# A change to a kernel

A Trainium2 kernel in raw Bass. Each change is traced through the code before it is run; then its result is given, and at the end why.

## The inputs

From the reference program:

~~~python
D_MODEL = 1024
BATCH = 1
SEQ = 256
DEPTH = 2
GRID_W = 64
CTX_LEN = 256
N_MIXERS = 4
HEAD_DIM = 64
ATTN_SCALE = HEAD_DIM ** -0.5
ROPE_THETA = 10000.0
NORM_EPS = 1e-6
Q_BLOCK = 128
N_MOD = 6
DA_HEADS = D_MODEL // (2 * HEAD_DIM)
NA_HEADS = D_MODEL // HEAD_DIM
NA_ROWS_MAX = 8
NA_COLS = 16
LRU_WIDTH = D_MODEL
LRU_BLOCK = 256
LRU_BLOCKS = LRU_WIDTH // LRU_BLOCK
LRU_CONV = 4
LRU_C = 8.0
GQA_Q_HEADS = D_MODEL // HEAD_DIM
GQA_KV_HEADS = GQA_Q_HEADS // 4
D_FF = 4 * D_MODEL
N_FOX = 6
N_DSA = 5
N_SB = 5
N_IDX_HEADS = 8
IDX_DIM = 64
TOPK_MAX = 256
N_MEM = 256
N_CA_HEADS = 4
CA_HEAD_DIM = 128
D_FF_2 = 2816
N_BRANCH = 3
HALF_STEP = 0.5
FGATE_BIAS_OFFSET = 3.0
FOX_W = N_FOX * HEAD_DIM
DSA_W = N_DSA * HEAD_DIM
SB_W = N_SB * HEAD_DIM
CA_W = N_CA_HEADS * CA_HEAD_DIM
IN_SPLITS = (3 * FOX_W, N_FOX, 3 * DSA_W, N_IDX_HEADS * IDX_DIM, IDX_DIM, N_IDX_HEADS, 3 * SB_W, N_BRANCH * D_MODEL)
_drawn_inputs = setup_inputs
def setup_inputs(seed=0):
    out = dict(first_inputs(seed))
    for name, value in second_inputs(seed + 1).items():
        if name != "x":
            out[name + "_2"] = value
    return out
def setup_inputs(seed=0):
    import zlib
    import numpy as np
    out = dict(_drawn_inputs(seed))
    spreads = {}
    factors = {'norm1_g': 6.374,
     'norm2_g': 3.005,
     'a_q_norm_g': 8.0,
     'a_k_norm_g': 8.0,
     'a_lambda_q1': 4.54,
     'a_lambda_k1': 5.833,
     'a_lambda_q2': 4.504,
     'a_lambda_k2': 5.464,
     'a_subln_g': 5.749,
     'b_q_norm_g': 8.0,
     'b_k_norm_g': 8.0,
     'b_rpb': 8.0,
     'ffn1_norm_2': 4.157,
     'mix_norm_2': 2.883,
     'b_fgate_2': 49.704,
     'ca_norm_2': 8.0,
     'mem_norm_2': 8.0,
     'ffn2_norm_2': 5.457,
     'final_norm_2': 7.895}
    for name, (base, spread) in spreads.items():
        noise = np.random.default_rng([zlib.crc32(name.encode()), seed]).standard_normal(out[name].shape)
        drawn = base * np.exp(spread * noise) if base else spread * noise
        out[name] = jnp.asarray(drawn.astype(out[name].dtype))
    for name, factor in factors.items():
        out[name] = (out[name] * factor).astype(out[name].dtype)
    return out
~~~

## The kernel

This version passes the check below. Parts that the changes do not touch are left out, as marked.

~~~python
import math
from contextlib import ExitStack
import numpy as np
import concourse.bass as bass
from concourse import mybir
F32 = mybir.dt.float32
F32R = mybir.dt.float32r
I32 = mybir.dt.int32
ALU = mybir.AluOpType
ACT = mybir.ActivationFunctionType
AXIS = mybir.AxisListType
P = 128
D = 1024
KT = D // P
S = 256
CTX = slice(0, S)
LAT = slice(S, 2 * S)
ALL = slice(0, 2 * S)
DEPTH = 2
HEAD = 64
GRID_W = 64
# ... lines 22 to 24 left out
MOD_BLOCKS = N_MOD * D // 256
FIRST_MOD = 2 * D // 256
LATER_MOD = DEPTH * MOD_BLOCKS - FIRST_MOD
QK_MOD = 20
EPS = 1e-6
# ... lines 30 to 33 left out
N_FOX, N_DSA, N_SB, N_IDX = 6, 5, 5, 8
TOPK = min(256, S // 4)
LAST_Q = HEAD + N_IDX
FOX_W, DSA_W, SB_W = N_FOX * HEAD, N_DSA * HEAD, N_SB * HEAD
# ... lines 38 to 46 left out
SCALE = HEAD ** -0.5
# ... lines 48 to 117 left out
class Pool:
    def __init__(self, banks, full, free):
        self.banks, self.full, self.free = banks, full, free
        self.n, self.emptied, self.where, self.otherwise = 0, 0, {}, set()
# ... lines 122 to 126 left out
    def take(self, key):
        assert key not in self.where, key
        t = self.where[key] = self.n
        self.n += 1
        at = self.following()
        self.order.append(at)
        self.left_out = 0
        self.last[at] = t
        return self.banks[at]
    def taken_by(self, key):
        return self.banks[self.order[self.where[key]]]
    def taken_at(self, key):
        return self.banks[self.order[self.where[key]]]
    def taken(self):
        return self.last.get(self.following(), -1) + 1
    def nth(self, key):
        return self.where[key] + 1
    def bank(self, key):
        t = self.where[key]
        while self.emptied in self.otherwise:
            self.emptied += 1
        assert t == self.emptied, (key, t, self.emptied)
        self.emptied += 1
        return self.banks[self.order[t]]
    def emptied_otherwise(self, key):
        self.otherwise.add(self.where[key])
# ... lines 153 to 155 left out
    def more(self, sem, n=1):
        self.count[sem.name] = self.count.get(sem.name, 0) + n
        return self.count[sem.name]
# ... lines 159 to 166 left out
def last_unit(i, lag):
    h, rest = divmod(i - lag - 3, 4)
    return h if rest == 0 and 0 <= h < DA_HEADS else None
def stick_step(i, lag):
    h, rest = divmod(i - lag, 2)
    return h if rest == 0 and 0 <= h < N_SB else None
STICK_STEPS = 2 * (N_SB - 1) + 8
# ... lines 174 to 180 stand in the diff
GATE_TILES = 3 * D // P
LATE_GATES = GATE_TILES - 4
def gate_tile(i):
    if i < STICK_FROM:
        return i
# ... lines 186 to 191 left out
MOD_GROUPS = ((0, FIRST_MOD), (FIRST_MOD, 16), (FIRST_MOD + 16, 16), (FIRST_MOD + 32, 8))
# ... lines 193 to 202 left out
def program(nc, I, out):
    ctx = ExitStack()
    with ctx:
        start = (nc.sbuf_base + 31) // 32 * 32
        here, where = [start], {}
        ctx.enter_context(nc.sbuf_tensor("arena", [P, ARENA // 4], F32))
        def over(name, shape, at, dt=F32):
# ... lines 210 to 217 left out
        def sem(name):
            sems[name] = ctx.enter_context(nc.semaphore(name))
            return sems[name]
# ... lines 221 to 225 left out
        BIG = place("BIG", [P, 14336])
# ... lines 227 to 241 left out
        RM = place("RM", [P, S])
        XQ = place("XQ", [P, 2, 2 * S])
        T12 = place("T12", [P, 2, S])
        T1, T2 = T12[:, 0, :], T12[:, 1, :]
        NT = T12[:, :, :].rearrange("p a b -> p (a b)")
# ... lines 247 to 249 left out
        TMP = place("TMP", [P, 2, 512])
        SQ = place("SQ", [P, 2, 512])
        RQ = place("RQ", [P, 2, 512])
        mx = place("mx", [P, 2, 4])
        nm = place("nm", [P, 2, 2])
# ... lines 255 to 262 left out
        score = XQ
# ... lines 264 to 270 left out
        def squares(k):
            return Pb[:, k, :] if k < 6 else Lb[:, k - 6, :]
        def C(name):
            a, n = CONST[name]
            return con[:, a:a + n]
# ... lines 276 to 289 left out
        bias = [BIG[:, 2048:4096], BIG[:, 12288:14336], HTf[:, 4:8, :], Oa[:, 4:8, :]]
        bias = [(x if c < 2 else x.rearrange("p a b -> p (a b)")).rearrange("p (t h k) -> p t h k", t=2, h=4)
                for c, x in enumerate(bias)]
        FQ, FV = big(0, N_FOX, S), big(1536, 2, FOX_W)
        DQ, DK, DV = big(2304, 3, S), big(3072, 3, S), big(3840, 2, DSA_W)
        IQ, IK = big(4480, 4, S), big(5504, 1, S)
        SQb, SK, SV = big(6016, 3, S), big(6784, 3, S), big(7552, 2, SB_W)
# ... lines 297 to 304 left out
        M = G[:, 0:KT, :]
# ... lines 306 to 310 left out
        def quarter(t, j):
            return t[:, j // 2, j % 2 * S:(j % 2 + 1) * S]
        def bias_rows(c):
            out = []
            for t in range(2):
                for r in range(2):
                    at = 4 * c * RPB_R * RPB_C + (NA_ROWS_MAX - 1 - 2 * t - r) * RPB_C + NA_COLS - 1
                    for h in range(4):
                        src = bass.AP(tensor=I["b_rpb"].tensor, offset=at + h * RPB_R * RPB_C - (GRID_W - 1),
                                      ap=[[1, GRID_W], [RPB_C, S // GRID_W], [1, GRID_W]])
                        dst = bias[c][(1 - r) * GRID_W:(2 - r) * GRID_W, t, h, :].rearrange("p (a b) -> p a b", b=GRID_W)
# ... lines 322 to 326 left out
        O_AT = {"fox": 0, "dsa": 3, "sb": 6, "near": 0, "mem": 0}
# ... lines 328 to 331 left out
        a_full, a_free = sem("a_full"), sem("a_free")
        v_full, v_free = sem("v_full"), sem("v_free")
        A, V = Pool(pa, a_full, a_free), Pool(pv, v_full, v_free)
# ... lines 335 to 360 left out
        sq_ready = sem("sq_ready")
# ... lines 362 to 390 left out
        ch_rounded = sem("ch_rounded")
        cl_ready = sem("cl_ready")
        ix_used = sem("ix_used")
        ch_ready = sem("ch_ready")
        g_ready = sem("g_ready")
# ... lines 396 to 401 stand in the diff
        z_one = sem("z_one")
        z_exp = sem("z_exp")
        z_att = sem("z_att")
        act_step = sem("act_step")
        dve_step = sem("dve_step")
# ... lines 407 to 411 left out
        def columns(w, c0, n, split=True):
# ... lines 413 to 420 left out
        def columns_of_modulation(m):
            layer, n = divmod(FIRST_MOD + m, MOD_BLOCKS)
# ... lines 423 to 460 left out
        def head_out(w, heads, last=slice(0, HEAD)):
# ... lines 462 to 508 left out
        def halves_of(i):
            _, tiles, width, parts = blocks[i]
# ... lines 511 to 522 left out
        def pair_tiles(dq, dk):
            return [(dq, 0), (dq, 1), (dq, 2), (dk, 0), (dk, 1), (dk, 2)]
        def rotations(l):
            return ([((("iq", l), "qk"), j, IQ[:, j, :]) for j in range(4)] + [(("ik", l), 0, IK[:, 0, :])]
                    + [((("dsa", l), "qk"), j, x[0:HEAD if j == 2 else P, t, :])
                       for j, (x, t) in enumerate(pair_tiles(DQ, DK))])
        def wide_queries(key, j):
# ... lines 530 to 539 stand in the diff
            return slice(h % 2 * HEAD, h % 2 * HEAD + HEAD), O_AT["sb"] + h // 2
        def value_tiles(i, c):
            return [(V if i == 0 and t == 3 else A, ("v", i, c, t)) for t in range(4)]
        def qk_tiles(i):
            q, k = (Qa, Ka) if i == 0 else (Qn, Ka)
# ... lines 545 to 554 left out
        for name, key in (("norm1", "norm1_g"), ("norm2", "norm2_g"), ("bmod", "b_mod"), ("ffn1", "ffn1_norm_2"),
                          ("mix", "mix_norm_2"), ("ca", "ca_norm_2"), ("mem", "mem_norm_2"), ("ffn2", "ffn2_norm_2"),
                          ("subln", "a_subln_g")):
            put_rows(name, I[key].rearrange("l (k p) -> (l k) p", p=P))
        put_rows("final", I["final_norm_2"].rearrange("(k p) -> k p", p=P))
        for name, key in (("aq", "a_q_norm_g"), ("ak", "a_k_norm_g"), ("bq", "b_q_norm_g"), ("bk", "b_k_norm_g")):
# ... lines 561 to 569 left out
        def _(pe):
            seen = Seen()
            state = {"block": 0, "raw": 0, "split": 0, "used": 0}
            def mm(o, lhsT, rhs, start, stop, full=None):
                m = nc.tensor.matmul(o, lhsT=lhsT, rhs=rhs, start=start, stop=stop)
                if full is not None:
                    m.then_inc(full, 1)
# ... lines 577 to 585 left out
            def view(x, i):
                _, tiles, width, _ = blocks[i]
# ... lines 588 to 600 left out
            def group3(pool, key, o, pairs, ready=False):
                if pool.taken():
                    pe.wait_ge(pool.free, pool.taken())
                bank = pool.take(key)
# ... lines 605 to 609 left out
            def group(pool, key, o, pairs):
                if pool.taken():
                    pe.wait_ge(pool.free, pool.taken())
                bank = pool.take(key)
                for i, (a, b, ready) in enumerate(pairs):
                    if ready is not None:
                        ready()
                    last = i == len(pairs) - 1
                    mm(o(bank), a, b, i == 0, last, pool.full if last else None)
# ... lines 619 to 656 left out
            def values_half(keys, toks, n, r):
                wh, wl = split_slot()
                for t, (pool, key) in enumerate(keys):
                    if r == 0:
                        if pool.taken():
                            pe.wait_ge(pool.free, pool.taken())
                        bank = pool.take(key)
                    else:
                        bank = pool.taken_by(key)
# ... lines 666 to 685 left out
            def norm(key, tcols):
                N = tcols.stop - tcols.start
                if key in POOLED:
                    group(A, key, lambda b: b[:, 0:N],
                          [(C("ones")[:, 0:P], squares(0)[:, 0:N],
# ... lines 691 to 700 stand in the diff
                        pe.wait_ge(v_free, V.taken())
                    b = V.take((key, k))
                    for t in range(tiles):
                        turn(b[:, t * P:(t + 1) * P], tok[:, t, k * P:(k + 1) * P], v_full if t == tiles - 1 else None)
            def turn_rows(key, rows):
# ... lines 706 to 722 left out
            def fold_group(g):
                pe.wait_ge(mod_copied, g + 1)
                if A.taken():
                    pe.wait_ge(a_free, A.taken())
# ... lines 727 to 749 left out
            def diff_attention(tag, todo, behind):
                A.width = 2
                V.even()
                def outputs_turned(i):
                    h = last_unit(i, 9)
                    if h is not None:
                        pe.wait_ge(on_ready, h + 1)
                        if A.taken():
                            pe.wait_ge(a_free, A.taken())
# ... lines 759 to 761 left out
                for i in range(len(todo) + 3):
# ... lines 763 to 772 left out
                    if 0 <= i - 2 < len(todo):
                        u = i - 2
                        pe.wait_ge(pn_ready, seen.more(pn_ready))
                        if A.taken():
                            pe.wait_ge(a_free, A.taken())
# ... lines 778 to 796 left out
            def attention(tag, todo, scores, values, o_rows, also=lambda i: None, behind=lambda i: None):
                for i in range(len(todo) + 3):
# ... lines 799 to 818 left out
                    if i >= 3:
                        u = i - 3
                        h, qt, nk = todo[u]
# ... lines 822 to 827 left out
            def sub(h):
                return slice(h % 2 * HEAD, h % 2 * HEAD + HEAD)
# ... lines 830 to 862 left out
            def first_layer(i):
# ... lines 864 to 904 left out
                if i == 0:
# ... lines 906 to 918 left out
                    N, tc = 512, ALL
                    src = ht(ALL)
                    def head_done(k):
                        if k == 4:
                            rest_turned()
                        pe.wait_ge(a_free, A.nth((("att", i), "OT", k)))
                else:
# ... lines 926 to 930 left out
                    N, tc = S, LAT
# ... lines 932 to 995 left out
            def rotate(tag, j, x):
                pe.wait_ge(a_free, A.nth((tag, j)))
                n = x.shape[0]
                group(V, (tag, j, "r"), lambda b: b[0:n, 0:S], [(C("halves")[0:n, 0:n], x, None)])
            def mixer(l):
                pe.wait_ge(const_late, 16)
                norm(("mix", l), LAT)
                turns = rotations(l)
                def turned(block_):
# ... lines 1005 to 1014 stand in the diff
                        pe.wait_ge(v_free, V.taken())
                    b = V.take(("iw", l))
                    for t in range(2):
                        m = nc.tensor.transpose(b[:, t * N_IDX:(t + 1) * N_IDX], DQ[HEAD:LAST_Q, 2, t * P:(t + 1) * P],
                                                C("ident")[HEAD:LAST_Q, HEAD:LAST_Q])
# ... lines 1020 to 1032 left out
                for n in range(3):
# ... lines 1034 to 1037 left out
                    index(6 + n)
                section_values(("fv", l), FOX_W + N_FOX)
                index(10)
                section_values(("dv", l), DSA_W)
                index(12)
# ... lines 1043 to 1048 stand in the diff
                        b = V.take(("cum", l))
                        mm(b[:, 0:P], fgw[:, 0, :], C("upto"), True, True)
                        mm(b[:, P:S], fgw[:, 0, :], C("ones")[:, 0:P], True, False)
                        mm(b[:, P:S], fgw[:, 1, :], C("upto"), False, True, v_full)
                section_values(("sv", l), SB_W)
# ... lines 1054 to 1078 left out
                def branch(br, columns_):
                    at, heads = ((O_AT["fox"], N_FOX), (O_AT["dsa"], N_DSA), (O_AT["sb"], N_SB))[br]
# ... lines 1081 to 1132 left out
            def cross(l):
# ... lines 1134 to 1148 left out
                def values(h, t):
                    if t == 0:
                        pe.wait_ge(a_free, A.nth((("cv", l), 1)))
# ... lines 1152 to 1168 left out
            for t in range(2):
                for half in range(2):
                    if A.taken():
                        pe.wait_ge(a_free, A.taken())
# ... lines 1173 to 1177 left out
        def _(act):
            seen = Seen()
            steps = [0]
            def step(ins):
                steps[0] += 1
                ins.then_inc(act_step, 1)
                act.wait_ge(act_step, steps[0])
# ... lines 1185 to 1201 left out
            def rounded(hi, t):
                act.wait_ge(t_ready, seen.more(t_ready))
                nc.scalar.activation(hi, t, ACT.Copy).then_inc(hi_ready, 1)
            def square(k, tcols, source):
                act.wait_ge(v_free, V.nth(source))
                nc.scalar.activation(squares(k)[:, 0:tcols.stop - tcols.start], XT[:, k, tcols], ACT.Square).then_inc(sq_ready, 1)
# ... lines 1208 to 1221 left out
            def inverse_root(root, mean, sums, count):
                nc.scalar.activation(root, sums, ACT.Ln, bias=C("eps"), scale=1.0 / count).then_inc(log_ready, 1)
                nc.scalar.activation(mean, sums, ACT.Identity, bias=C("eps"), scale=1.0 / count)
                act.wait_ge(log_ready, seen.more(log_ready))
                nc.scalar.activation(root, root, ACT.Exp, scale=-0.5).then_inc(a_free, 1)
            def shifted(shift, tcols, layer):
                for k in range(KT):
                    act.wait_ge(t_ready, seen.more(t_ready))
                    for half, w in halves(tcols):
# ... lines 1231 to 1243 stand in the diff
                    for k in range(KT):
                        rounded(quarter(HTh, X_AT + k), TMP[:, k % 2, 0:S])
            def halves(tcols):
                return [x for x in ((CTX, 1), (LAT, 0)) if tcols in (x[0], ALL)]
            def copy(key, dst, src, scale=1.0, func=ACT.Copy):
                act.wait_ge(a_full, A.nth(key))
                b = A.bank(key)
                nc.scalar.activation(dst, src(b), func, scale=scale).then_inc(a_free, 1)
            def copy_group(g):
                first, count = MOD_GROUPS[g]
                act.wait_ge(mod_used, first + count)
                if g >= 2:
                    act.wait_ge(a_full, A.nth(("modt", g - 2)))
                nc.scalar.activation(modtwo[:, g % 2, :], mod_sum[:, 0:256], ACT.Copy).then_inc(mod_copied, 1)
            def copy_folded(g):
                act.wait_ge(a_full, A.nth(("modt", g)))
# ... lines 1260 to 1263 left out
                nc.scalar.activation(modt[:, g % 2, 0:2 * n], b[:, 0:2 * n], ACT.Copy).then_inc(a_free, 1)
            def diff_attention(tag, todo, also):
                for i in range(HEAD_NORM_STEPS + 3):
                    if i < len(todo):
                        h, t, n = todo[i]
                        act.wait_ge(mx_ready, i + 1)
                        for m in range(2):
                            nc.scalar.activation(Pb[:, i % 3 * 2 + m, 0:n], V.taken_at((tag, "S", i, m))[:, 0:n], ACT.Exp,
                                                 bias=nm[:, i % 2, m:m + 1], scale=1.0,
                                                 accum_out=lsum[:, h % 3, m, t:t + 1]).then_inc(v_free, 1)
                    also(i)
                    if 0 <= i - 2 < len(todo):
                        u = i - 2
                        n = todo[u][2]
                        if u >= 1 and last_unit(i - 1, 9) is not None:
                            act.wait_ge(a_free, A.nth((tag, "OT", last_unit(i - 1, 9))))
                        copy((tag, "T", u), PT[:, u % 2, 0:n], lambda b: b[:, 0:n])
                    if 0 <= i - 4 < len(todo):
                        u = i - 4
                        h, t, _ = todo[u]
# ... lines 1284 to 1289 left out
                    if h is not None:
                        act.wait_ge(om_ready, h + 1)
                        x = oroot[:, h % 2, :]
                        nc.scalar.activation(x, omean[:, h % 2, :], ACT.Ln).then_inc(log_ready, 1)
                        act.wait_ge(log_ready, seen.more(log_ready))
                        nc.scalar.activation(x, x, ACT.Exp, scale=-0.5).then_inc(or_ready, 1)
                    h = last_unit(i, 9)
                    if h is not None:
                        act.wait_ge(a_full, A.nth((tag, "OT", h)))
                        b = A.bank((tag, "OT", h))
                        nc.scalar.activation(HTh[:, h, :], b[:, 0:512], ACT.Copy, scale=gq[:, 4:5]).then_inc(oh_ready, 1)
            def attention(tag, todo, also=lambda i: None, after=lambda i: None):
                for i in range(len(todo) + 2):
                    if i < len(todo):
                        n = todo[i][2]
                        act.wait_ge(v_free, V.nth((tag, "S", i)))
                        nc.scalar.activation(Pb[:, i % 3 * 2, 0:n], Lb[:, i % 2 * 2, 0:n], ACT.Exp,
                                             bias=nm[:, i % 2, 0:1], scale=-1.0,
# ... lines 1308 to 1314 left out
            def near_attention(tag):
                for s in range(len(NEAR_STEPS) + 2):
                    if s < len(NEAR_STEPS):
                        for m in range(2):
                            act.wait_ge(v_free, V.nth((tag, "S", s, m)))
                            nc.scalar.activation(Pb[:, s % 3 * 2 + m, :], Lb[:, s % 2 * 2 + m, :], ACT.Exp,
                                                 bias=nm[:, s % 2, m:m + 1], scale=-1.0,
# ... lines 1322 to 1325 left out
            def first_layer(i):
                if i == 0:
# ... lines 1328 to 1337 left out
                    nc.scalar.activation(lamt[:, 2:4], lamt[:, 0:2], ACT.Exp).then_inc(lam_e, 1)
# ... lines 1339 to 1341 left out
                for j in range(len(tiles) + 1):
                    if i and 1 <= j <= KT:
                        act.wait_ge(ct_ready, j)
                        nc.scalar.activation(HTh[:, j - 1, CTX], TMP[:, (j - 1) % 2, CTX], ACT.Copy).then_inc(ch_rounded, 1)
                    for t in ((0, 1) if j == 0 else (j,) if 1 < j < len(tiles) else ()):
                        dst, c, _ = tiles[t]
                        n = c.stop - c.start
                        act.wait_ge(a_full, A.nth(("qk", i, t)))
# ... lines 1350 to 1352 left out
                        nc.scalar.activation(SQ[:, t % 2, 0:n], made, ACT.Square).then_inc(a_free, 1)
                        if t % 2:
                            prepare()
                    if j >= 1:
                        c = tiles[j - 1][1]
                        n = c.stop - c.start
                        act.wait_ge(a_full, A.nth(("qs", i, j - 1)))
# ... lines 1360 to 1374 left out
                if i == 0:
# ... lines 1376 to 1384 left out
                    N, tc = 512, ALL
                else:
                    near_attention(("att", i))
                    N, tc = S, LAT
                for n in range(4):
                    square_block(("o", i), n, 2, tc)
                norm(("n2", i), tc, RS, 3, layer=i, rest=True)
                for c in range(FF1 // P // CHUNK + 1):
# ... lines 1393 to 1399 stand in the diff
                        for j in range(CHUNK):
                            copy((("up", i), c * CHUNK + j), XQ[:, j % 2, 0:N], lambda b: b[:, 0:N], 1.0, ACT.Relu)
                            if j % 2:
                                prepare()
                            rounded(HID1h[:, c % 2, j, 0:N], TMP[:, j % 2, 0:N])
# ... lines 1405 to 1421 left out
            def ffn(l, which):
# ... lines 1423 to 1433 left out
                if l == 0 and which == 1:
                    act.wait_ge(ang_ok, seen.more(ang_ok))
                    nc.scalar.activation(C("sin"), C("sin"), ACT.Sin).then_inc(rope_ok, 1)
                    nc.scalar.activation(C("cos"), C("cos"), ACT.Sin).then_inc(rope_ok, 1)
# ... lines 1438 to 1445 left out
                        scaled(n - 1)
                        square(n - 1, LAT, ((tag, "dn"), n - 1))
                    if n == KT - 1:
                        scaled(n)
                    prepare()
# ... lines 1451 to 1469 stand in the diff
                for t in range(2):
                    act.wait_ge(a_full, A.nth((key, t)))
                    b = A.bank((key, t))
                    if key[0] == "fv":
# ... lines 1474 to 1481 stand in the diff
                        act.wait_ge(a_full, A.nth(((tag, "qk"), j)))
                        b = A.bank(((tag, "qk"), j))
                        nc.scalar.activation(x[0:HEAD, t, :], b[0:HEAD, 0:S], ACT.Copy, scale=SCALE)
                        nc.scalar.activation(x[HEAD:LAST_Q, t, :], b[HEAD:LAST_Q, 0:S], ACT.Copy).then_inc(a_free, 1)
                    else:
                        copy(((tag, "qk"), j), x[:, t, :], lambda b: b[:, 0:S], SCALE if j < 3 else 1.0)
                    if j % 2:
                        prepare()
            def mixer(l):
# ... lines 1491 to 1495 left out
                for j in range(N_FOX):
                    act.wait_ge(a_full, A.nth((("fqk", l), j)))
                    b = A.bank((("fqk", l), j))
                    x, scale = (FQ, SCALE) if j < 3 else (FK, 1.0)
                    for h in (j % 3 * 2, j % 3 * 2 + 1):
                        ins = nc.scalar.activation(x[own_rows(h), h, :], b[own_rows(h), 0:S], ACT.Copy, scale=scale)
                    ins.then_inc(a_free, 1)
                    if j % 2:
                        prepare()
                        index(l, 6 + j // 2)
                section_values(("fv", l), FV)
                index(l, 10)
                section_values(("dv", l), DV)
                act.wait_ge(fb_ready, seen.more(fb_ready))
                step(nc.scalar.activation(fg[:, :, :], fga[:, :, :], ACT.Abs))
# ... lines 1511 to 1517 stand in the diff
                    if h is not None:
                        act.wait_ge(v_free, V.nth(("z", l, h)))
                        e = ZL[:, h % 4, :]
                        step(nc.scalar.activation(e, Z[:, h % 3, :], ACT.Abs))
                        step(nc.scalar.activation(e, e, ACT.Exp, scale=-1.0))
                        nc.scalar.activation(e, e, ACT.Ln, bias=C("ones")[:, 0:1]).then_inc(z_log, 1)
                    h = stick_step(step_, 5)
                    if h is not None:
                        act.wait_ge(v_free, V.nth(("za", l, h)))
                        nc.scalar.activation(TMP[:, h % 2, :], ZL[:, h % 4, :], ACT.Exp).then_inc(z_exp, 1)
# ... lines 1528 to 1536 left out
                def opened(a, b):
                    act.wait_ge(a_free, A.nth((("g", l), b - 1)))
# ... lines 1539 to 1553 left out
                for n in range(KT):
                    act.wait_ge(t_ready, seen.more(t_ready))
                    nc.scalar.activation(quarter(HTh, M_AT[n]), TMP[:, n % 2, 0:S], ACT.Copy).then_inc(m_hi, 1)
# ... lines 1557 to 1606 left out
        def _(dve):
# ... lines 1608 to 1610 left out
            def step(ins):
                steps[0] += 1
                ins.then_inc(dve_step, 1)
                dve.wait_ge(dve_step, steps[0])
# ... lines 1615 to 1637 left out
            def rest(hi, lo, t):
# ... lines 1639 to 1660 left out
            def add_group(g):
                first, count = MOD_GROUPS[g]
                layer, block = divmod(first, MOD_BLOCKS)
                bias_ = ROWS["bmod"] + layer * N_MOD * KT
                dve.wait_ge(a_free, A.nth(("modt", g)))
# ... lines 1666 to 1684 left out
            def gains(i, *norms):
                for which in norms:
                    name, at = (("norm1", 1), ("norm2", 4))[which]
                    for w in range(2):
                        step(v.scalar_tensor_tensor(AM[:, which, :, w], MOD[:, i, at * KT:(at + 1) * KT, w], 1.0,
                                                    col(name, i * KT, KT), ALU.add, ALU.mult))
            def newton(r, x, t):
# ... lines 1692 to 1700 stand in the diff
                        for half, gain, r in terms:
                            ins = v.scalar_tensor_tensor(TMP[:, k % 2, half], XT[:, k, half], gain(k), r, ALU.mult, ALU.mult)
                        ins.then_inc(t_ready, 1)
                    if k:
                        j = k - 1
                        dve.wait_ge(hi_ready, seen.more(hi_ready))
                        for half, _, _ in terms:
# ... lines 1708 to 1717 left out
            def normed_quarters(tcols, gain, r, at, tiles=range(KT)):
                for k in range(tiles.start, tiles.stop + 1):
                    if k < tiles.stop:
                        v.scalar_tensor_tensor(TMP[:, k % 2, 0:S], XT[:, k, tcols], gain(k), r, ALU.mult, ALU.mult).then_inc(t_ready, 1)
                    if k > tiles.start:
                        rest(quarter(HTh, at + k - 1), quarter(HTl, at + k - 1), TMP[:, (k - 1) % 2, 0:S])
            def norm(key, name, k0):
                root(key, RS, S)
                normed_quarters(LAT, lambda k: col(name, k0 + k), RS[:, 0:S], X_AT)
# ... lines 1727 to 1737 left out
            def residual(keys, factor, tiles=range(KT), per_block=0):
                for k in tiles:
                    dve.wait_ge(v_full, V.nth(keys(k)))
                    b = V.bank(keys(k))
                    v.scalar_tensor_tensor(XT[:, k, LAT], b[:, 0:S], factor, XT[:, k, LAT],
                                           ALU.mult, ALU.add).then_inc(v_free, 1)
# ... lines 1744 to 1748 left out
            def diff_attention(tag, todo, also):
                for i in range(HEAD_NORM_STEPS + 3):
# ... lines 1751 to 1756 left out
                    if 0 <= i - 1 < len(todo):
# ... lines 1758 to 1764 left out
                        v.scalar_tensor_tensor(p0, Pb[:, u % 3 * 2 + 1, 0:n], c, p0, ALU.mult, ALU.add).then_inc(pn_ready, 1)
                    h = last_unit(i, 10)
                    if h is not None:
                        dve.wait_ge(oh_ready, h + 1)
                        b = A.taken_at((tag, "OT", h))
                        v.scalar_tensor_tensor(HTl[:, h, :], b[:, 0:512], gq[:, 4:5], HTh[:, h, :].bitcast(F32),
                                               ALU.mult, ALU.subtract).then_inc(a_free, 1)
                    if 0 <= i - 3 < len(todo):
                        u = i - 3
                        h, t, _ = todo[u]
# ... lines 1775 to 1793 left out
            def attention(tag, todo, mask, scale, o_dst, also=lambda i: None):
                for i in range(len(todo) + 3):
# ... lines 1796 to 1809 left out
                    if i >= 3:
                        h, t, _ = todo[i - 3]
# ... lines 1812 to 1814 left out
            def sub(h):
                return slice(h % 2 * HEAD, h % 2 * HEAD + HEAD)
            def near_attention(tag):
                for s in range(len(NEAR_STEPS) + 3):
                    if s < len(NEAR_STEPS):
# ... lines 1820 to 1822 left out
                        for m in range(2):
                            h = 2 * pair + m
                            key = (tag, "S", s, m)
                            at, first = s % 2 * 2 + m, mx[:, s % 2, m:m + 1]
# ... lines 1827 to 1860 left out
            def first_layer(i):
# ... lines 1862 to 1871 left out
                else:
                    dve.wait_ge(a_free, A.nth(("n1", i)))
# ... lines 1874 to 1877 left out
                for j in range(len(tiles) + 1):
                    if j < len(tiles):
# ... lines 1880 to 1884 left out
                        dve.wait_ge(a_free, A.nth(("qs", i, j)))
# ... lines 1886 to 1896 left out
                if i == 0:
# ... lines 1898 to 1907 left out
                    N, tc = 512, ALL
                else:
                    near_attention(("att", i))
                    N, tc = S, LAT
                residual_gated(lambda k: (("o", i), k), i, 2, tc, 2, last=(0,))
                norm_mod(("n2", i), tc, 1, i)
                prepare((1,))
                for c in range(FF1 // P // CHUNK + 1):
# ... lines 1916 to 1922 stand in the diff
                            t = TMP[:, j % 2, 0:N]
                            dve.wait_ge(a_free, A.nth(key))
                            v.tensor_tensor(t, XQ[:, j % 2, 0:N], XQ[:, j % 2, 0:N], ALU.mult).then_inc(t_ready, 1)
                            if j % 2:
                                prepare()
                            rest(HID1h[:, c % 2, j, 0:N], HID1l[:, c % 2, j, 0:N], t)
# ... lines 1929 to 1935 left out
            def scaled(name, l, k):
                v.tensor_scalar(TMP[:, k % 2, 0:S], XT[:, k, LAT], col(name, l * KT + k), None, ALU.mult).then_inc(t_ready, 1)
# ... lines 1938 to 1948 left out
            def ffn(l, which):
                tag = ("f", l, which)
                for j in range(FF2 // P):
# ... lines 1952 to 1956 left out
                    v.tensor_tensor(XQ[:, j % 2, 0:S], b[:, 0:S], RS[:, 0:S], ALU.mult).then_inc(v_free, 1)
# ... lines 1958 to 1963 left out
                    v.tensor_tensor(t, t, XQ[:, j % 2, 0:S], ALU.mult).then_inc(t_ready, 1)
# ... lines 1965 to 1993 left out
            def merge(l, br, blocks_=range(2)):
                dve.wait_ge(g_ready, 3 * l + br + 1)
                for n in [4 * c + j for c in blocks_ for j in range(4)]:
# ... lines 1997 to 1999 left out
                    dst = M[:, n, :] if br == 0 else T12[:, n % 2, :]
                    if br == 2 and n >= 2:
                        dve.wait_ge(m_ready, l * KT + n - 1)
                    v.tensor_tensor(dst, b[:, 0:S], G[:, br * KT + n, :], ALU.mult).then_inc(v_free, 1)
                    if br == 1:
                        dve.wait_ge(v_free, V.nth(key))
                        step(v.tensor_tensor(M[:, n, :], M[:, n, :], dst, ALU.add))
                    if br == 2:
                        dve.wait_ge(v_free, V.nth(key))
                        v.tensor_tensor(TMP[:, n % 2, 0:S], M[:, n, :], dst, ALU.add).then_inc(t_ready, 1)
                    if n % 4 == 3:
                        prepare()
            def mixer(l):
# ... lines 2013 to 2024 stand in the diff
                            ins = v.scalar_tensor_tensor(s, x, wix[:, t, h:h + 1], s, ALU.mult, ALU.add)
                        ins.then_inc(ix_used, 1)
                        dve.wait_ge(ix_used, seen.more(ix_used))
                def index_weights():
                    dve.wait_ge(v_full, V.nth(("iw", l)))
                    b = V.bank(("iw", l))
                    v.tensor_scalar(wix[:, :, :].rearrange("p t h -> p (t h)"), b[:, 0:2 * N_IDX], float(np.float32(N_IDX ** -0.5)),
                                    float(np.float32(HEAD ** -0.5)), ALU.mult, ALU.mult).then_inc(v_free, 1)
                    dve.wait_ge(v_free, V.nth(("iw", l)))
                def forget_bias():
                    for t in range(2):
                        dve.wait_ge(a_free, A.nth((("fv", l), t)))
# ... lines 2037 to 2055 left out
                for b_ in range(2, 20):
# ... lines 2057 to 2060 left out
                    if done_ in TURNS:
                        for key, n, x in turns[slice(*TURNS[done_])]:
                            dve.wait_ge(a_free, A.nth((key, n)))
# ... lines 2064 to 2074 left out
                def stick(step_):
# ... lines 2076 to 2085 left out
                    if h is not None:
                        dve.wait_ge(v_full, V.nth(("za", l, h)))
                        b = V.bank(("za", l, h))
                        v.tensor_tensor(ZL[:, h % 4, :], b[:, 0:512], ZL[:, h % 4, :], ALU.add).then_inc(v_free, 1)
# ... lines 2090 to 2161 left out
        def _(pool):
# ... lines 2163 to 2166 left out
            def step(ins):
                steps[0] += 1
                ins.then_inc(pool_step, 1)
                pool.wait_ge(pool_step, steps[0])
# ... lines 2171 to 2249 left out
                        nc.gpsimd.tensor_tensor(z, z, C("before"), ALU.mult).then_inc(z_one, 1)
# ... lines 2251 to 2254 left out
                        nc.gpsimd.tensor_tensor(w, w, C("before"), ALU.mult).then_inc(z_att, 1)
# ... lines 2256 to 2262 left out
        def _(sp):
# ... lines 2264 to 2307 left out
~~~

## The check

Each version is built for the chip and then run in the instruction-level simulator with its race detector on. The run must end, and the outputs must be finite and agree with the reference within bounds. A version can fail by a data race, a semaphore race, a deadlock, NaN or inf, wrong values, a read of memory that it has not written, or a refusal by the build. The simulator fills memory that was never written with NaN and refuses most reads of bytes that still belong to an earlier tile.

## Change 1, to the kernel above

~~~diff
--- before.py
+++ after.py
@@ -174,7 +174,8 @@
 STICK_FROM = 2 * N_FOX
 MIX_STEPS = STICK_FROM + STICK_STEPS
 TURNS = {1: (0, 2), 2: (2, 4), 3: (4, 6), 4: (6, 7), 5: (7, 9), 6: (9, 11)}
-INDEXED = {6: 0, 7: 1, 8: 2, 10: 3, 12: 4}
+INDEXED = {6: 0, 7: 1, 8: 2, 10: 3, 12: 4, 13: 5}
+INDEX_BANKS = ((0, 0, 4), (0, 4, 4), (1, 0, 2), (1, 2, 2), (1, 4, 2), (1, 6, 2))
 SEARCHED = {11: ((0, 0), (0, 1)), 12: ((0, 2),), 13: ((0, 3),), 16: ((1, 0), (1, 1)), 17: ((1, 2), (1, 3)),
             18: ((1, 4), (1, 5)), 19: ((1, 6), (1, 7))}
 SEARCH_PARTS = (4, 8)
@@ -396,6 +397,7 @@
         z_dif = sem("z_dif")
         silu_ready = sem("silu_ready")
         log_ready = sem("log_ready")
+        root_ready = sem("root_ready")
         m_hi = sem("m_hi")
         m_ready = sem("m_ready")
         z_log = sem("z_log")
@@ -530,10 +532,6 @@
             return (2 * j, 2 * j + 1) if key[0][0] == "dsa" and j < N_DSA // 2 else ()
         def memory_tiles(n):
             return range(min(3 * n, KT), min(3 * n + 3, KT))
-        def index_steps(n):
-            if n < 2:
-                return [(0, 4 * n + h) for h in range(4)]
-            return [(1, h) for h in ((0, 1, 2, 3), (4, 5), (6, 7))[n - 2]]
         def stick_place(h):
             if h == N_SB - 1:
                 return slice(HEAD, P), O_AT["dsa"] + N_DSA // 2
@@ -691,10 +689,12 @@
                             lambda: pe.wait_ge(sum_ready, seen.more(sum_ready, KT - 2))),
                            (C("ones")[:, 0:P], squares(KT - 1)[:, 0:N],
                             lambda: pe.wait_ge(sq_ready, seen.more(sq_ready, KT)))])
-                    return
-                group(A, key, lambda b: b[:, 0:N],
-                      [(C("ones")[:, 0:P], squares(k)[:, 0:N], lambda: pe.wait_ge(sq_ready, seen.more(sq_ready)))
-                       for k in range(KT)])
+                else:
+                    group(A, key, lambda b: b[:, 0:N],
+                          [(C("ones")[:, 0:P], squares(k)[:, 0:N], lambda: pe.wait_ge(sq_ready, seen.more(sq_ready)))
+                           for k in range(KT)])
+                if key != ("n1", 1):
+                    A.emptied_otherwise(key)
             def turn_in(key, tok, tiles):
                 for k in range(KT):
                     if V.taken():
@@ -1005,10 +1005,16 @@
                     for key, n, x in turns[slice(*TURNS[block_])]:
                         rotate(key, n, x)
                 def index(block_):
-                    for t, h in index_steps(INDEXED[block_]):
-                        nk = P * (t + 1)
-                        group(A, ("ix", l, t, h), lambda b: b[:, 0:nk],
-                              [(IQ[sub(h), h // 2, t * P:(t + 1) * P], IK[sub(h), 0, 0:nk], None)])
+                    u = INDEXED[block_]
+                    t, first, n = INDEX_BANKS[u]
+                    nk = P * (t + 1)
+                    if A.taken():
+                        pe.wait_ge(a_free, A.taken())
+                    b = A.take(("ix", l, u))
+                    for j in range(n):
+                        h = first + j
+                        mm(b[:, j * nk:(j + 1) * nk], IQ[sub(h), h // 2, t * P:(t + 1) * P], IK[sub(h), 0, 0:nk],
+                           True, True, a_full if j == n - 1 else None)
                 def index_weights():
                     pe.wait_ge(a_free, A.nth(((("dsa", l), "qk"), 2)))
                     if V.taken():
@@ -1043,6 +1049,7 @@
                 for j, offsets in enumerate(((0, P), (0, HEAD), (0, P))):
                     linear(A, (("sb", l), "qk"), 2 * j, offsets, hx, S)
                     if j == 0:
+                        index(13)
                         pe.wait_ge(f_ready, seen.more(f_ready))
                         if V.taken():
                             pe.wait_ge(v_free, V.taken())
@@ -1231,13 +1238,21 @@
                         ins = nc.scalar.activation(HTh[:, k, half], TMP[:, k % 2, half], ACT.Identity,
                                                    bias=MOD[:, layer, shift * KT + k, w:w + 1])
                     ins.then_inc(hi_ready, 1)
-            def norm(key, tcols, root, shift=None, mean=XQ[:, 0, :], split=False, layer=0, rest=False):
+            def norm(key, tcols, root, shift=None, mean=None, split=False, layer=0, rest=False):
                 N = tcols.stop - tcols.start
                 act.wait_ge(a_full, A.nth(key))
-                b = A.bank(key)
-                inverse_root(root[:, 0:N], mean[:, 0:N], b[:, 0:N], D)
+                if mean is not None:
+                    b = A.bank(key)
+                    inverse_root(root[:, 0:N], mean[:, 0:N], b[:, 0:N], D)
+                else:
+                    b, r = A.taken_at(key), root[:, 0:N]
+                    nc.scalar.activation(r, b[:, 0:N], ACT.Ln, bias=C("eps"), scale=1.0 / D).then_inc(log_ready, 1)
+                    act.wait_ge(log_ready, seen.more(log_ready))
+                    nc.scalar.activation(r, r, ACT.Exp, scale=-0.5).then_inc(root_ready, 1)
                 if rest:
                     prepare((1,))
+                if key == ("nm",):
+                    act.wait_ge(a_free, A.nth(key))
                 if shift is not None:
                     shifted(shift, LAT if key == ("n1", 1) else tcols, layer)
                 elif split:
@@ -1393,7 +1408,7 @@
                     if i == DEPTH - 1 and c == MEMORY_CHUNK + 1:
                         for k in range(KT):
                             square(k, CTX, ("m", k))
-                        norm(("nm",), CTX, RM, None, SQ[:, 0, :])
+                        norm(("nm",), CTX, RM)
                     if c < FF1 // P // CHUNK:
                         if c >= 2:
                             act.wait_ge(v_full, V.nth((("dn", i, c - 2), KT - 1)))
@@ -1451,19 +1466,16 @@
                 log_exp_table()
                 square(KT - 1, LAT, ((tag, "dn"), KT - 1))
             def index(l, block_):
-                for t, h in index_steps(INDEXED[block_]):
-                    nk = P * (t + 1)
-                    i = h + t * N_IDX
-                    act.wait_ge(a_full, A.nth(("ix", l, t, h)))
-                    b = A.bank(("ix", l, t, h))
-                    if i >= 4:
-                        act.wait_ge(ix_used, l * 2 * N_IDX + i - 3)
-                    nc.scalar.activation(quarter(TMP, i % 4)[:, 0:nk], b[:, 0:nk], ACT.Relu).then_inc(a_free, 1)
-            def pairs_of(key, dst, scale=lambda j: 1.0, func=ACT.Copy):
+                u = INDEXED[block_]
+                if u >= 2:
+                    act.wait_ge(ix_used, l * 2 * N_IDX + sum(n for _, _, n in INDEX_BANKS[:u - 1]))
+                copy(("ix", l, u), TMP[:, u % 2, :], lambda b: b[:, 0:512], 1.0, ACT.Relu)
+            def pairs_of(key, dst, scale=lambda j: 1.0, func=ACT.Copy, after=lambda j: None):
                 for j, x in enumerate(dst):
                     copy((key, j), x, lambda b: b[:, 0:S], scale(j), func)
                     if j % 2:
                         prepare()
+                    after(j)
             def section_values(key, dst):
                 prepare()
                 n = dst.shape[2]
@@ -1474,8 +1486,9 @@
                         nc.scalar.activation(fga[:, t, :], b[:, n:n + N_FOX], ACT.Copy)
                     nc.scalar.activation(dst[:, t, :], b[:, 0:n], ACT.Copy).then_inc(a_free, 1)
                 prepare()
-            def section(tag, q, k):
-                pairs_of((tag, "qk"), [x[:, t, :] for x, t in pair_tiles(q, k)], lambda j: SCALE if j < 3 else 1.0)
+            def section(tag, q, k, after):
+                pairs_of((tag, "qk"), [x[:, t, :] for x, t in pair_tiles(q, k)], lambda j: SCALE if j < 3 else 1.0,
+                         after=after)
             def dsa_section(tag):
                 for j, (x, t) in enumerate(pair_tiles(DQ, DK)):
                     if j == 2:
@@ -1511,7 +1524,7 @@
                 step(nc.scalar.activation(fg[:, :, :], fg[:, :, :], ACT.Exp, scale=-1.0))
                 nc.scalar.activation(fg[:, :, :], fg[:, :, :], ACT.Ln, bias=C("ones")[:, 0:1]).then_inc(fe_ready, 1)
                 index(l, 12)
-                section(("sb", l), SQb, SK)
+                section(("sb", l), SQb, SK, lambda j: index(l, 13) if j == 1 else None)
                 section_values(("sv", l), SV)
                 def stick(step_):
                     h = stick_step(step_, 1)
@@ -1692,9 +1705,15 @@
                 step(v.scalar_tensor_tensor(t, r, -0.5, r, ALU.mult, ALU.mult))
                 step(v.tensor_tensor(t, t, x, ALU.mult))
                 step(v.scalar_tensor_tensor(r, t, 1.5, r, ALU.add, ALU.mult))
-            def root(key, r, N, mean=XQ[:, 0, :]):
+            def root(key, r, N):
+                dve.wait_ge(root_ready, seen.more(root_ready))
+                if A.where[key]:
+                    dve.wait_ge(a_free, A.where[key])
+                x, r, t = A.taken_at(key)[:, 0:N], r[:, 0:N], NT[:, 0:N]
+                step(v.scalar_tensor_tensor(t, r, -0.5 / D, r, ALU.mult, ALU.mult))
+                v.scalar_tensor_tensor(t, x, D * EPS, t, ALU.add, ALU.mult).then_inc(a_free, 1)
                 dve.wait_ge(a_free, A.nth(key))
-                newton(r[:, 0:N], mean[:, 0:N], NT[:, 0:N])
+                step(v.scalar_tensor_tensor(r, t, 1.5, r, ALU.add, ALU.mult))
             def normed(terms, shift):
                 for k in range(KT + 1):
                     if k < KT:
@@ -1916,7 +1935,7 @@
                     if i == DEPTH - 1 and c == MEMORY_CHUNK:
                         turn_in("m", 2)
                     if i == DEPTH - 1 and c == MEMORY_CHUNK + 1:
-                        root(("nm",), RM, S, SQ[:, 0, :])
+                        root(("nm",), RM, S)
                     if c < FF1 // P // CHUNK:
                         for j in range(CHUNK):
                             key = (("up", i), c * CHUNK + j)
@@ -2013,12 +2032,14 @@
                 if l == 0:
                     dve.wait_ge(rope_ok, seen.more(rope_ok, 2))
                 turns = rotations(l)
-                def index(n):
-                    for t, h in index_steps(n):
-                        i = h + t * N_IDX
-                        dve.wait_ge(a_free, A.nth(("ix", l, t, h)))
-                        x = quarter(TMP, i % 4)[:, 0:P * (t + 1)]
-                        s = score[:, t, 0:P * (t + 1)]
+                def index(u):
+                    t, first, n = INDEX_BANKS[u]
+                    nk = P * (t + 1)
+                    dve.wait_ge(a_free, A.nth(("ix", l, u)))
+                    s = score[:, t, 0:nk]
+                    for j in range(n):
+                        h = first + j
+                        x = TMP[:, u % 2, j * nk:(j + 1) * nk]
                         if h == 0:
                             ins = v.tensor_scalar(s, x, wix[:, t, h:h + 1], None, ALU.mult)
                         else:
~~~

### Trace

**1. The hunks, in order.**
- `INDEXED` gains `13: 5`; `INDEX_BANKS` lists (t, first head, count) per PSUM bank.
- New semaphore `root_ready`.
- `index_steps` is removed.
- PE `norm`: adds `A.emptied_otherwise(key)` for every key but `("n1", 1)`.
- PE `index`: one A bank `("ix", l, u)` takes n matmuls, with one `a_full` increment.
- PE: `index(13)` at `j == 0` of the `sb` section.
- ACT `norm`: without `mean`, Ln and Exp into `root`, incrementing `root_ready` and not `a_free`. `("nm",)` adds an `a_free` wait.
- ACT: the `("nm",)` call drops its `mean`.
- ACT `index`: one Relu of 512 columns into `TMP[:, u % 2, :]`. `pairs_of` gains `after`.
- ACT `section` passes `after`, and calls `index(l, 13)` at `j == 1`.
- DVE `root`: reads the A bank directly and increments `a_free`.
- DVE: the `("nm",)` call drops its `mean`.
- DVE `index(u)` reads column slices of `TMP[:, u % 2]`.

**2. Bank coverage.** For u = 0, 1: nk = 128, n = 4, 512 columns. For u = 2 to 5: nk = 256, n = 2, 512 columns. Every column that ACT reads in `b[:, 0:512]` was written. Each matmul has start and stop set and nothing accumulates. The Trainium skill, "PSUM — Partial Sum Buffer", states that `first_mm` clears bits and leaves data, so earlier slices survive. Heads 0 to 7 are covered once for each t.

**3. Row tiles inside one index bank.** The operands are `IQ[sub(h), h // 2, ...]` and `IK[sub(h), 0, 0:nk]`, with `sub(h) = slice(h % 2 * HEAD, h % 2 * HEAD + HEAD)`. The contraction is 64 partitions.
- u = 0: h = 0 reads partitions 0:64 and writes columns 0:128. h = 1 reads 64:128 and writes 128:256. h = 2 reads 0:64 and writes 256:384. h = 3 reads 64:128 and writes 384:512.
- u = 2: h = 0 reads 0:64 and writes 0:256. h = 1 reads 64:128 and writes 256:512.
- u = 5: h = 6 and 7 alternate the same way.

The stationary operand has 128 columns, so every matmul writes all four quadrants of `b`. The Trainium skill, "TensorE: Matmul & The Clock Gate", states that the row tile follows the operands' start partition and that matmuls in distinct row groups run concurrently. Consecutive heads are therefore row tiles 0 and 64.

Does anything separate them? The loop body is a bare `mm(..., a_full if j == n - 1 else None)`. It has no wait, and only the last matmul increments. Program order fixes start and completion order, but it does not prevent overlap across row groups. The PSUM page states that different row tiles may not access one bank at the same time, that software must synchronise them, and that two such writes of one tiling mode into one bank and quadrant also raise the collision error. The removed code called `group(A, ("ix", l, t, h), ...)` per head, so each head took its own bank. That separation is gone. This is a PSUM bank conflict in the first `index` call of layer 0, present on every schedule.

**4. Order of emptying.** PE takes the two `sb` tiles of `linear(..., 0, (0, P), ...)` and then `("ix", l, 5)`. ACT copies j = 0 and j = 1, then `after(1)` empties `("ix", l, 5)`. These agree, so the assertion in `bank` holds for them. Norm keys enter `otherwise` and are skipped. `("n1", 1)` stays out; its ACT call is left out and must pass `mean`.

**5. `ix_used` values.** ACT overwrites `TMP[:, u % 2]`, last read for bank u − 2. The wait is 16·l plus the counts of banks 0 to u − 2: u = 2 gives 4, u = 3 gives 8, u = 4 gives 10, u = 5 gives 12. DVE increments once per head, reaching 4, 8, 10, 12, 14, 16, so each value matches. The total per layer stays 16, which agrees with `l * 2 * N_IDX`. For u = 0 and 1 the whole of each `TMP` half is written without an `ix_used` wait. The old first eight writes covered columns 0:128 of each quarter, and ACT's own `rounded` reads in `norm` cover columns 0:256. The DVE call site of `index(5)` is left out, as is its position against the `SEARCHED` steps 16 onward.

**6. `a_free` with two incrementers.** Let w be `A.where[key]`. DVE waits for `root_ready`, then `a_free >= w`, and then increments to w + 1. Can ACT's increment for bank w + 1 land first, so that a wait for w + 1 is met by the wrong increment?
- For `("nm",)`, ACT's next act is `copy((("up", i), ...))`, and `act.wait_ge(a_free, A.nth(key))` holds it back.
- For norms with `shift` or `split`, ACT next waits on `t_ready`. DVE gives that only after `root`, which includes its own `dve.wait_ge(a_free, A.nth(key))`.
- Calls with neither option lie in lines left out.

No fault shows in the printed lines.

**7. PSUM access in `root`.** ACT's Ln read of the bank completes before the Exp (`log_ready`), and the Exp increments `root_ready`, which DVE waits for. The two engines do not overlap on the bank. The DVE instruction has one PSUM input, `x`, and one SBUF input, `t`, which is legal. PE retakes the bank only after DVE's `a_free` increment. The three DVE instructions are chained by `step`, the `a_free` wait and `step`.

**8. Arithmetic.** Old: t = −0.5·r²·(sum/D + eps), then r = (t + 1.5)·r. New: t = (−0.5/D)·r², then (sum + D·EPS)·t, which is the same product. `root_ready` counts one per mean-less norm on both sides, provided every such norm has a `root` call.

**9. Waits removed with the old blocks.** The per-head `a_full` and `a_free` waits become per-bank waits with matching counts. `SQ[:, 0, :]` and `XQ[:, 0, :]` lose a writer and a reader together. The old `i - 3` wait is replaced by the values in step 5.

**10. Weighing.** The norm changes come first in time, and their printed waits close. The risk there rests on calls left out, where a semaphore race on `a_free` remains possible but is not shown. The conflict of step 3 follows from printed lines alone and does not depend on timing: alternating row tiles write one bank back to back with no wait. It should be met at the first index bank of layer 0 and reported as a PSUM bank conflict.

Verdict before the run: it fails with a data race (chance of passing: 14 in 100).

### Result

The version failed with a data race.

~~~text
PsumBankConflict: PSUM bank conflict (core 0): PE WRITE(pa1) and the earlier PE WRITE(pa1) both use PSUM bank 1, partitions 0-31, and nothing orders them: the earlier instruction is PE instruction #7635 and engine PE is only synchronized with PE instructions through #7582. PSUM collision: two Tensor Engine matmuls from different row tiles (stationary operands at SBUF partitions 0 and 64, tiling mode 64x128) write the same PSUM bank quadrant (partitions 0-127 and 0-127) without ordering. The PE array runs different row tiles of one tiling mode concurrently; on trn2 this is NRT error 1004 (PSUM_COLLISION) at 4 or more fp32 columns per matmul and silently wrong sums at 1-2 columns.
Prior Instruction I-8895 :  PE Matmult wait:S[a_free]>=235 out=[dt.float32@pa1_set:[[512, 128], [1, 128]]] in=[dt.float32@BIG_54_set+5504:[[14336, 64], [1, 128]], dt.float32@BIG_54_set+4480:[[14336, 64], [1, 128]]] start_tensor_calc=True stop_tensor_calc=True tile_size=(64, 128) tile_position=(0, 0) 
Current Instruction I-8896 :  PE Matmult out=[dt.float32@pa1_set+128:[[512, 128], [1, 128]]] in=[dt.float32@BIG_54_set+923008:[[14336, 64], [1, 128]], dt.float32@BIG_54_set+921984:[[14336, 64], [1, 128]]] start_tensor_calc=True stop_tensor_calc=True tile_size=(64, 128) tile_position=(64, 0) 
~~~

## Trying a fix

Step 3 found this fault: I-8895 and I-8896 are heads 0 and 1 of bank 0, at row tiles 0 and 64, writing `pa1` columns 0 and 128 unordered. Giving each bank heads of one parity keeps it to one row tile, without added waits.

~~~diff
--- before.py
+++ after.py
@@ -176,5 +176,5 @@
 TURNS = {1: (0, 2), 2: (2, 4), 3: (4, 6), 4: (6, 7), 5: (7, 9), 6: (9, 11)}
 INDEXED = {6: 0, 7: 1, 8: 2, 10: 3, 12: 4, 13: 5}
-INDEX_BANKS = ((0, 0, 4), (0, 4, 4), (1, 0, 2), (1, 2, 2), (1, 4, 2), (1, 6, 2))
+INDEX_BANKS = ((0, 0, 4), (0, 1, 4), (1, 0, 2), (1, 1, 2), (1, 4, 2), (1, 5, 2))
 SEARCHED = {11: ((0, 0), (0, 1)), 12: ((0, 2),), 13: ((0, 3),), 16: ((1, 0), (1, 1)), 17: ((1, 2), (1, 3)),
             18: ((1, 4), (1, 5)), 19: ((1, 6), (1, 7))}
@@ -1013,5 +1013,5 @@
                     b = A.take(("ix", l, u))
                     for j in range(n):
-                        h = first + j
+                        h = first + 2 * j
                         mm(b[:, j * nk:(j + 1) * nk], IQ[sub(h), h // 2, t * P:(t + 1) * P], IK[sub(h), 0, 0:nk],
                            True, True, a_full if j == n - 1 else None)
@@ -2039,5 +2039,5 @@
                     s = score[:, t, 0:nk]
                     for j in range(n):
-                        h = first + j
+                        h = first + 2 * j
                         x = TMP[:, u % 2, j * nk:(j + 1) * nk]
                         if h == 0:
~~~

The banks now hold heads 0 2 4 6, 1 3 5 7, then 0 2, 1 3, 4 6, 5 7, so queue order suffices inside each. Counts and `ix_used` values stay, and head 0 still starts each sum. The first bank now reads all four `IQ` tiles; they precede `IK` in `rotations`, so the wait for `IK` likely covers them. The sums round in another order, and a later `a_free` fault in left-out norm calls may have been hidden. Chance of passing: 77 in 100.

The patched version passed the check.

The passing run confirms the cause: with one head parity per bank, queue order is enough inside each. This cures the fault in the program itself, adds no waits and keeps the packing, though the patched version was not run on a chip. It gives up the ascending head order of the sums. That the wait for `IK` covers all four `IQ` tiles is a guess at left-out lines, and the printed lines do not show it.

## Why change 1 failed

The deciding rule is in the Trainium skill, "PSUM — Partial Sum Buffer": different row tiles may not use one bank at once, and software must order them. Before the change, `group(A, ("ix", l, t, h), ...)` gave each head its own bank.

A chip would be harmed too (not run): the same page reports error 1004 at four or more fp32 columns, and these matmuls write 128.

The trace in hindsight. Step 3 decided it, and it holds. Step 6 is inexact: with `rest=True`, as for `("n2", i)`, ACT runs `prepare((1,))`, whose body is left out, before it waits on `t_ready`.

Steps 4, 5, 6 and 8 rested partly on left-out lines: the `("n1", 1)` call, the DVE call of `index(5)`, norms without `shift` or `split`, and the pairing of `root` calls. The patched version leaves the `norm` and `root` code unchanged and keeps the `ix_used` values 4, 8, 10 and 12. Its pass therefore settles those doubts for the check: the possible `a_free` semaphore race of steps 6 and 10 was not reported there.

To carry over. When a change packs several matmuls into one PSUM bank, list each matmul's operand start partition. Matmuls from different row tiles of one tiling mode, such as partitions 0 and 64, that write the same quadrant of one bank need more than queue order, such as a semaphore wait between them, even at disjoint columns. Otherwise give each row tile its own bank.
